# A change to a kernel

A Trainium2 kernel in raw Bass. Each change is traced through the code before it is run; then its result is given, and at the end why.

## The inputs

From the reference program:

~~~python
D_MODEL = 2048
BATCH = 1
SEQ = 256
DEPTH = 1
N_Q_HEADS = 16
N_KV_HEADS = 4
Q_GROUP = N_Q_HEADS // N_KV_HEADS
HEAD_DIM = 128
WINDOW = 128
BLOCK = 128
ATTN_WIDTH = N_Q_HEADS * HEAD_DIM
KV_WIDTH = N_KV_HEADS * HEAD_DIM
SSM_WIDTH = D_MODEL // 2
SSM_GROUP = 16
SSM_GROUPS = SSM_WIDTH // SSM_GROUP
SSM_STATE = 64
DT_MIN = 1e-3
DT_MAX = 1e-1
PEER_HEADS = 8
N_KEYS = 128
N_EXPERTS = N_KEYS * N_KEYS
PEER_QDIM = 256
PEER_HALF = PEER_QDIM // 2
PEER_TOPK = 16
PEER_TOKEN_BLOCK = 128
RMS_EPS = 1e-6
IN_WIDTH = ATTN_WIDTH + 2 * KV_WIDTH + SSM_WIDTH + 2 * D_MODEL
IN_SPLITS = (ATTN_WIDTH, ATTN_WIDTH + KV_WIDTH, ATTN_WIDTH + 2 * KV_WIDTH,
             ATTN_WIDTH + 2 * KV_WIDTH + SSM_WIDTH,
             ATTN_WIDTH + 2 * KV_WIDTH + SSM_WIDTH + D_MODEL)
MIX_WIDTH = D_MODEL
ATTN_WIDTH_2 = MIX_WIDTH // 2
REC_WIDTH = MIX_WIDTH - ATTN_WIDTH_2
N_ATTN_HEADS = 8
V_HEAD_DIM = ATTN_WIDTH_2 // N_ATTN_HEADS
QK_NOPE_DIM = 128
QK_ROPE_DIM = 64
Q_BLOCK = 128
def setup_inputs(seed=0):
    out = dict(first_inputs(seed))
    for name, value in second_inputs(seed + 1).items():
        if name != "x":
            out[name + "_2"] = value
    return out
def setup_inputs(seed=0):
    import zlib
    import numpy as np
    out = dict(_drawn_inputs(seed))
    spreads = {}
    factors = {'mix_norm_g': 3.569,
     'q_norm_g': 6.414,
     'k_norm_g': 6.442,
     'attn_sink': 3.943,
     'ssm_a_re': 64.0,
     'q_norm_g_2': 2.703,
     'k_head_norm_g_2': 2.68,
     'b_rgate_2': 6.192,
     'b_igate_2': 2.901,
     'ffn_norm_g_2': 7.547,
     'ssm_b_re': 2.902,
     'ssm_b_im': 2.893,
     'ssm_c_re': 2.805,
     'ssm_c_im': 2.923,
     'ffn_norm_g': 4.398,
     'conv_b_2': 3.257,
     'attn_out_norm_g_2': 2.903,
     'rec_out_norm_g_2': 2.909}
    for name, (base, spread) in spreads.items():
        noise = np.random.default_rng([zlib.crc32(name.encode()), seed]).standard_normal(out[name].shape)
        drawn = base * np.exp(spread * noise) if base else spread * noise
        out[name] = __import__('jax').numpy.asarray(drawn.astype(out[name].dtype))
    for name, factor in factors.items():
        out[name] = (out[name] * factor).astype(out[name].dtype)
    return out
~~~

## The kernel

This version passes the check below. Parts that the changes do not touch are left out, as marked.

~~~python
from contextlib import ExitStack
import numpy as np
import concourse.bass as bass
from concourse import mybir
F32 = mybir.dt.float32
I32 = mybir.dt.int32
U32 = mybir.dt.uint32
ALU = mybir.AluOpType
ACT = mybir.ActivationFunctionType
AX = mybir.AxisListType.X
ds = bass.ds
P = 128
T = 256
NT = T // P
D = 2048
KD = D // P
SLOTS = 8
SLOT = 2048
KS = 4
# ... lines 20 to 24 left out
GQ = NQ // NKV
# ... lines 26 to 30 left out
TOK_G = P // TOPK
GRP = P // TOK_G
RING = 8
GATHERS = 2 * UNITS * TOPK
DENSE = 32
DENSE_E = DENSE * NKEY
# ... lines 37 to 52 left out
class Steps:
    def __init__(self, eng, sem):
        self.eng, self.sem, self.n = eng, sem, 0
    def add(self, ins):
        ins.then_inc(self.sem, 1)
        self.n += 1
        return self.n
    def wait(self, upto=None):
        upto = self.n if upto is None else upto
        if upto:
            self.eng.wait_ge(self.sem, upto)
    def link(self, ins):
        self.add(ins)
        self.wait()
    def clear(self):
        self.wait()
        self.eng.sem_clear(self.sem)
        self.n = 0
def down_place(u, k):
    return TOPK + (u - 1) * 2 * TOPK + 2 * k + 1 if u else k
def up_place(u, g):
    return TOPK + u * 2 * TOPK + 2 * g if u < UNITS - 1 else GATHERS - TOPK + g
def quarter_at(n):
# ... lines 76 to 83 stand in the diff
    return min(max(n - FIRST_UP, 0) * 4 // 3, 4 * DENSE)
def two_blocks(nc, a, out):
    ctx = ExitStack()
    with ctx:
        def sb(name, cols, dt=F32):
            return ctx.enter_context(nc.sbuf_tensor(name, [P, cols], dt))
        def sem(name):
            return ctx.enter_context(nc.semaphore(name))
        wring = sb("wring", SLOTS * SLOT)
        big = sb("big", SLOTS * SLOT)
        xs = sb("xs", NT * D)
        hs = sb("hs", NT * D)
        ht = sb("ht", KD * T)
        sc = sb("sc", 7168)
        cn = sb("cn", 912)
        wslot = wring[:, :].rearrange("p (s c) -> p s c", s=SLOTS)
        gslot = big[:, :].rearrange("p (s c) -> p s c", s=SLOTS)
        x = xs[:, :].rearrange("p (t c) -> p t c", t=NT)
        h = hs[:, :].rearrange("p (t c) -> p t c", t=NT)
        hT = ht[:, :].rearrange("p (k n) -> p k n", k=KD)
        uT = hs[:, 0:2048].rearrange("p (k n) -> p k n", k=SSM_K)
        yT = hs[:, 2048:4096].rearrange("p (k n) -> p k n", k=SSM_K)
        proj = big[:, 0:14336].rearrange("p (t c) -> p t c", t=NT)
        C_K, C_V, C_GA, C_GB = 2048, 2560, 3072, 5120
        ident = cn[:, 0:128]
# ... lines 109 to 124 left out
        psum = [ctx.enter_context(nc.psum_tensor(f"bank{i}", [P, 512], F32)) for i in range(8)]
# ... lines 126 to 184 left out
        sk_done = sem("key_scores_done")
        sk_evac = sem("key_scores_evacuated")
        topk_v = sem("topk_values")
        topk_e = sem("topk_exp")
        stage_ready = sem("indices_ready")
        spread_ready = sem("indices_spread")
        turned = sem("indices_turned")
        stage_t_ready = sem("indices_by_row_ready")
        row_full = [sem(f"row_full{b}") for b in range(RING)]
        dots_done = sem("expert_dots")
        up_used = sem("up_rows_used")
        gelu_ready = sem("gelu_ready")
        wrep_ready = sem("weights_spread")
        v_done = sem("weights_turned")
        stat_ready = sem("weight_blocks_ready")
        acc_used = sem("row_sums_used")
        sdn_full = [sem(f"dense_down_full{b}") for b in range(2)]
        sdn_used = sem("dense_down_used")
        sup_full = [sem(f"dense_up_full{b}") for b in range(2)]
        sup_used = sem("dense_up_used")
        dd_evac = sem("dense_down_evacuated")
        du_evac = sem("dense_up_evacuated")
# ... lines 207 to 212 stand in the diff
        x_dense = sem("x_with_dense_experts")
        out_done = sem("out_done")
        par_loaded = sem("par_loaded")
        par_t = sem("par_transposed")
        par_ready = sem("par_ready")
        rope_loaded = sem("rope_loaded")
        inv_ready = sem("inv_freq_ready")
        ang_ready = sem("angles_ready")
        trig_ready = sem("trig_ready")
        c_msq = sem("latent_msq")
        c_rms = sem("latent_rms")
        c_ready = sem("latents_normed")
        gates_loaded = sem("gates_loaded")
        xc_ready = sem("conv_ready")
        gate_mm = sem("gate_products")
        gate_act = sem("gates_activated")
        lru_act = sem("lru_activated")
        lru_dve = sem("lru_elementwise")
        lam_act = sem("lambda_exp")
        lam_dve = sem("lambda_decay")
        qk2_msq = sem("qk2_msq")
        qk2_rms = sem("qk2_rms")
# ... lines 235 to 272 left out
        rot = big[:, 15104:16128].rearrange("p (i c n) -> p i c n", i=2, c=2)
        pw = [sc[0:64, i * 128:(i + 1) * 128] for i in range(14)]
        step2 = sc[0:64, 1800:1802]
        (rQK, rSQ, rGQ, rQT, rVN, rDI, rS, rPT, rSM) = cut(0, [1280, 1280, 640, 1280, 256, 512, 768, 512, 64])
        qk = sc[:, rQK[0]:rQK[1]].rearrange("p (t j c) -> p t j c", t=NT, j=GQ + 1)
        qk_sq = sc[:, rSQ[0]:rSQ[1]]
        g_qk = sc[:, rGQ[0]:rGQ[1]].rearrange("p (j c) -> p j c", j=GQ + 1)
        qkT = sc[:, rQT[0]:rQT[1]].rearrange("p (j n) -> p j n", j=GQ + 1)
        v_sb = sc[:, rVN[0]:rVN[1]].rearrange("p (t c) -> p t c", t=NT)
        dist = sc[:, rDI[0]:rDI[1]].rearrange("p (t n) -> p t n", t=NT)
        NB = 3
        prob = sc[:, rS[0]:rS[1]].rearrange("p (i n) -> p i n", i=NB)
        probT = sc[:, rPT[0]:rPT[1]].rearrange("p (i k n) -> p i k n", i=2, k=NT)
        sm = sc[:, rSM[0]:rSM[1]]
        nmax_u, sum_u, sink_u = ([sm[:, 20 + NB * n + i:21 + NB * n + i] for i in range(NB)] for n in range(3))
        glu_sg = big[:, 14336:15360].rearrange("p (t c) -> p t c", t=NT)
        q_bank, k_bank, pt_bank, o_bank = tb, mb[0], tb[0], tb[1]
        UA = NT * GQ
        pqT = big[:, 0:4096].rearrange("p (k n) -> p k n", k=KD)
        key_n = big[:, 4096:6144].rearrange("p (h s c) -> p h s c", h=PH, s=2)
        keyT = big[:, 6144:8192].rearrange("p (j c) -> p j c", j=KD)
        kscore = wring[:, 8192:12288]
        dense_w = wring[:, 0:DENSE * T].rearrange("p (r n) -> p r n", r=DENSE)
# ... lines 296 to 301 stand in the diff
                                  256, 768, 768, 1024, 2048])
        assert rDO[1] <= 7168
        sub = lambda r: sc[:, r[0]:r[1]]
        usub = lambda r: sc[:, r[0]:r[1]].bitcast(U32)
        d_idx, u_idx, gate_m = usub(rDI2), usub(rUI), sub(rGM)
        tok_sel = sub(rTM).rearrange("p (t a n) -> p t a n", t=NT, a=3)
        selT = sub(rSL).rearrange("p (t a n) -> p t a n", t=NT, a=3)
        w_blocks = sub(rBL).rearrange("p (b g c) -> p b g c", b=2, g=GRP)
        dot_out = sub(rDO)
        acc_bank, dense_out, turn_bank, gate_bank = psum[0:4], psum[4:6], psum[6], psum[7]
        c2 = big[:, 0:2 * W_C].rearrange("p (t c) -> p t c", t=NT)
        xrT = big[:, 1664:3712].rearrange("p (k n) -> p k n", k=8)
        ygT = big[:, 3712:5760].rearrange("p (k n) -> p k n", k=8)
        q2 = big[:, 5760:8832].rearrange("p (t h c) -> p t h c", t=NT, h=NH2)
        kv2 = big[:, 8832:12928].rearrange("p (t h c) -> p t h c", t=NT, h=NH2)
        cT = big[:, 12928:14464].rearrange("p (k n) -> p k n", k=6)
        g_cq, g_ckv = big[:, 14464:14976], big[:, 14976:15232]
        g_qh, g_kh = big[:, 15232:15424], big[:, 15424:15616]
        pos_f, inv_freq = big[:, 15616:15618], big[:, 15618:15650]
        ang = big[:, 15650:15778].rearrange("p (j t c) -> p j t c", j=2, t=NT)
        rnd = big[:, 15778:15906].rearrange("p (j t c) -> p j t c", j=2, t=NT)
        trig = big[:, 15906:16034].rearrange("p (j t c) -> p j t c", j=2, t=NT)
        krr = big[:, 16034:16162].rearrange("p (t c) -> p t c", t=NT)
# ... lines 325 to 369 left out
        def _(sp):
# ... lines 371 to 376 left out
            def fill_round(w, r, col):
                for b in range(SLOTS):
                    k = (b % 4) * KS
                    fill(b, w[:, k:k + KS, ds(col + (b // 4) * 512, 512)], r)
# ... lines 381 to 398 left out
            def dense_experts(layer, r_pq, down_t, up_t):
                for r in range(DENSE):
                    b, n = r % 2, layer * DENSE + r
# ... lines 402 to 406 left out
                for m in range(DENSE):
                    b, n = m % 2, layer * DENSE + m
                    if m < 2:
                        sp.wait_ge(sdn_used, (layer + 1) * DENSE)
# ... lines 411 to 413 left out
                sp.wait_ge(sup_used, DENSE * (layer + 1))
# ... lines 415 to 443 left out
        def _(pool):
            st = Steps(pool, pls)
            st.add(pool.memset(ident, 0.0))
# ... lines 447 to 450 left out
            st.add(pool.affine_select(out=ident, in_=ident, compare_op=ALU.not_equal, fill=1.0, base=0,
# ... lines 452 to 482 left out
            def slot_free(layer, m):
# ... lines 484 to 488 left out
                elif m >= GATHERS - TOPK:
                    pool.wait_ge(up_used, layer * UNITS * GRP + m - (GATHERS - TOPK) + (UNITS - 1) * GRP + 1)
                elif (m - TOPK) % 2 == 0:
                    pool.wait_ge(up_used, layer * UNITS * GRP + (m - TOPK) // 2 + 1)
# ... lines 493 to 500 left out
            def gathers(layer, down, up):
                base = layer * UNITS
                for u in range(UNITS + 1):
                    for k in range(TOPK):
                        if u:
                            if k == 0:
                                pool.wait_ge(stage_t_ready, base + u)
                            i = (u - 1) * GRP + k
# ... lines 509 to 531 left out
        def _(pe):
            def dense_slot(b, r, lhs, used, kt=KD, w_cols=512):
                g, per = b // 4, kt // KS
                if b % per == 0 and used is not None:
                    pe.wait_ge(pair_evac[g if per == 4 else (b // 2) % 2], used)
                pair = g if per == 4 else (b // 2) % 2
                pe.wait_ge(wfull[b], r * 16 + 16)
                for kk in range(KS):
                    k = (b % per) * KS + kk
                    for t in range(NT):
                        mm = pe.matmul(dense_bank[2 * pair + t][:, 0:w_cols], lhs[:, k, t * P:(t + 1) * P],
                                       wslot[:, b, kk * w_cols:(kk + 1) * w_cols], start=(k == 0),
                                       stop=(k == kt - 1))
                mm.then_inc(wused[b], 1)
            def dense_slot_T(b, r, rhs, used):
                g = b // 4
                if b % 4 == 0 and used is not None:
                    pe.wait_ge(pair_evac[g], used)
                pe.wait_ge(wfull[b], r * 16 + 16)
                for kk in range(KS):
                    k = (b % 4) * KS + kk
                    for c in range(4):
                        mm = pe.matmul(dense_bank[2 * g + c // 2][:, (c % 2) * T:(c % 2 + 1) * T],
                                       wslot[:, b, kk * 512 + c * P:kk * 512 + (c + 1) * P], rhs[:, k, :],
                                       start=(k == 0 and c % 2 == 0), stop=(k == KD - 1), skip_group_check=True)
                mm.then_inc(wused[b], 1)
            batches = [0]
            def transpose_tiles(src, ready, level):
                for t in range(NT):
                    pe.wait_ge(ready, level + t + 1)
                    for kk in range(4):
# ... lines 563 to 565 left out
                        for j in range(4):
                            c = (kk * 4 + j) * P
                            tr = pe.transpose(tb[n % 2][:, j * P:(j + 1) * P], src[:, t, c:c + P], ident)
                        tr.then_inc(tb_filled, 1)
# ... lines 570 to 580 left out
            for j, w in enumerate((6, 7, 8, 9)):
                tr = pe.transpose(tb[0][:, j * 64:(j + 1) * 64], pw[w], ident[0:64, 0:64])
            tr.then_inc(sp_t, 1)
            def b_times_u(k, m):
                pe.wait_ge(bu_used, k * 8 + 2 * m + 2)
                for part in range(2):
                    for s in (2 * m, 2 * m + 1):
                        q, d = q_and_d(s)
                        rows = slice(32 * q, 32 * q + 32)
                        mm = pe.matmul(mb[s % 2][:, part * T:(part + 1) * T], b_t[rows, d, part, :],
                                       uT[rows, k, :], start=(part == 0),
                                       stop=True, skip_group_check=True)
                        if part == 1:
                            mm.then_inc(bu_done, 1)
            def c_times_states(k, m):
# ... lines 596 to 598 left out
                for n in range(2):
                    for s in (2 * m, 2 * m + 1):
                        q, d = q_and_d(s)
                        mm = pe.matmul(tb[1][32 * q:32 * q + 32, 0:T], c_p[:, n, d, q, :], states[s % 2][:, 1 - n, :],
                                       start=(d == 0 and n == 0), stop=(d == 1 and n == 1), skip_group_check=True)
                mm.then_inc(y_done, 1)
            def ssm_tile(k, r, slots):
# ... lines 606 to 608 left out
                for j in range(4):
                    tr = pe.transpose(mb[0][:, j * P:(j + 1) * P],
                                      c_st[:, j // 2, j % 2].rearrange("p u n -> p (u n)"), ident)
                tr.then_inc(ct_done, 1)
                pe.wait_ge(bpad_ready, k * 4 + 4)
                pe.wait_ge(bt_evac, k + 1)
                for d in range(2):
                    for part in range(2):
                        j = d * 2 + part
                        tr = pe.transpose(tb[0][:, j * P:(j + 1) * P],
                                          b_pad[:, d, part].rearrange("p q f c -> p (q f c)"), ident)
                tr.then_inc(bt_done, 1)
# ... lines 621 to 638 left out
            def glu_part(b, r, used, kk):
# ... lines 640 to 645 left out
                for t in range(NT):
                    mm = pe.matmul(dense_bank[2 * pair + t][:, :], yT[:, k, t * P:(t + 1) * P],
                                   wslot[:, b, kk * 512:(kk + 1) * 512], start=(k == 0), stop=(k == SSM_K - 1))
                if kk == KS - 1:
                    mm.then_inc(wused[b], 1)
            def attention_head(j, b0, r, used):
# ... lines 652 to 654 left out
                for t in range(NT):
                    pe.wait_ge(qk_ready, j + 1)
                    for i in range(GQ):
                        tr = pe.transpose(q_bank[t][:, i * P:(i + 1) * P], qk[:, t, i, :], ident)
                    tr.then_inc(qk_t, 1)
                for t in range(NT):
                    tr = pe.transpose(k_bank[:, t * P:(t + 1) * P], qk[:, t, GQ, :], ident)
                tr.then_inc(qk_t, 1)
# ... lines 663 to 667 left out
                def p_times_v(u):
                    pe.wait_ge(pt_evac, j * UA + u + 1)
                    pe.wait_ge(o_evac, j * UA + u + 2)
                    for n in range(NT):
                        mm = pe.matmul(o_bank[:, 0:P], v_sb[:, n, :],
                                       probT[:, u % 2, n, :], start=(n == 0), stop=(n == NT - 1))
                    mm.then_inc(o_done, 1)
# ... lines 675 to 677 left out
                for u in range(UA):
# ... lines 679 to 682 left out
                    for n in range(NT):
                        tr = pe.transpose(pt_bank[:, n * P:(n + 1) * P],
                                          prob[:, u % NB, n * P:(n + 1) * P], ident)
                    tr.then_inc(pt_done, 1)
# ... lines 687 to 704 left out
            def peer_scores(layer, r_pq, b_pq):
# ... lines 706 to 711 left out
                for n in range(4):
                    if n >= 2:
                        pe.wait_ge(keys_evac, 4 * layer + n - 1)
                    for j in range(4):
                        i = n * 4 + j
                        tr = pe.transpose(tb[n % 2][:, j * P:(j + 1) * P], key_n[:, i // 2, i % 2, :], ident)
                    tr.then_inc(keys_t, 1)
# ... lines 719 to 721 left out
                for n in range(8):
                    if n >= 2:
                        pe.wait_ge(sk_evac, 8 * layer + n - 1)
                    for j in range(4):
                        t, i = n // 4, (n % 4) * 4 + j
                        mm = pe.matmul(mb[n % 2][:, j * P:(j + 1) * P], pqT[:, i, t * P:(t + 1) * P],
                                       keyT[:, i, :], start=True, stop=True)
                    mm.then_inc(sk_done, 1)
            def down_quarter(layer, i):
                r, part = divmod(i, 4)
                bank = dense_out[r // 2 % 2]
                if part == 0:
                    pe.wait_ge(sdn_full[r % 2], 16 * (layer * (DENSE // 2) + r // 2 + 1))
                    if r % 2 == 0 and r >= 4:
                        pe.wait_ge(dd_evac, layer * (DENSE // 2) + r // 2 - 1)
                for k in range(4 * part, 4 * part + 4):
                    mm = pe.matmul(bank[:, (r % 2) * T:(r % 2 + 1) * T], sdn[:, r % 2, k * P:(k + 1) * P], hT[:, k, :],
                                   start=(k == 0), stop=(k == KD - 1), skip_group_check=True)
                if part == 3:
                    mm.then_inc(sdn_used, 1)
            def up_part(layer, i):
                c, r = divmod(i, DENSE)
                m = i // 4
                if i == 0:
                    pe.wait_ge(dd_evac, (layer + 1) * (DENSE // 2))
                    pe.wait_ge(gate_evac, (layer + 1) * GRP)
                if r == 0 and c:
                    pe.wait_ge(du_evac, 8 * layer + 2 * c)
                if r % 4 == 0:
                    pe.wait_ge(sup_full[m % 2], 16 * (layer * (DENSE // 2) + m // 2 + 1))
                for t in range(NT):
                    mm = pe.matmul(dense_out[t][:, :], dense_w[:, r, t * P:(t + 1) * P], sup[:, m % 2, r % 4, :],
                                   start=(r == 0), stop=(r == DENSE - 1))
                if r % 4 == 3:
                    mm.then_inc(sup_used, 1)
            def turn_indices(n):
                pe.wait_ge(spread_ready, n + 1)
                pe.matmul(turn_bank[:, 0:GRP], sub(rCA)[:, 0:P], tok_div, start=True, stop=True).then_inc(turned, 1)
            def turn_weights(n):
                pe.wait_ge(wrep_ready, n + 1)
                pe.matmul(turn_bank[:, GRP:2 * GRP], sub(rWR), tok_div, start=True, stop=True).then_inc(v_done, 1)
            def turn_selections(layer, t):
                pe.wait_ge(stage_t_ready, layer * UNITS + (t + 1) * PH)
                if t:
                    pe.wait_ge(gate_evac, layer * GRP + GRP // 2)
                for j in range(3):
# ... lines 768 to 783 stand in the diff
                    pe.wait_ge(stat_ready, layer * UNITS + u + 1)
                if u == PH and g % 4 == 0:
                    pe.wait_ge(acc_used, 32 * layer + 4 * (j + 1))
                pe.wait_ge(row_full[m % RING], 16 * (layer * (GATHERS // RING) + m // RING + 1))
                for q in range(4):
                    mm = pe.matmul(acc_bank[j][32 * q:32 * q + 32, :], w_blocks[:, u % 2, g, :],
                                   gslot[:, m % RING, q * 512:(q + 1) * 512], start=(u % PH == 0 and g % 4 == 0),
                                   stop=(u % PH == PH - 1 and g % 4 == 3), skip_group_check=True)
                mm.then_inc(up_used, 1)
            def expert_products(layer):
                base = layer * UNITS
                pe.wait_ge(sk_evac, 8 * (layer + 1))
                for i in range(quarter_at(0)):
                    down_quarter(layer, i)
                turn_indices(base)
                for u in range(UNITS + 1):
                    for g in range(GRP):
# ... lines 801 to 806 stand in the diff
                            turn_indices(base + 2 * u + 1 + g // 8)
                        if n in (70, 131):
                            turn_selections(layer, int(n == 131))
                        if u:
                            row_sums(layer, u - 1, g)
                        for i in range(quarter_at(n), quarter_at(n + 1)):
                            down_quarter(layer, i)
                        for i in range(up_part_at(n), up_part_at(n + 1)):
                            up_part(layer, i)
            peer_scores(0, R_PQ, B_PQ)
            expert_products(0)
            def lru_gates():
                pe.wait_ge(gates_loaded, 32)
                pe.wait_ge(xc_ready, 1)
                for hh in range(NH2):
                    if hh >= 2:
                        pe.wait_ge(gate_act, 2 * (hh - 1))
                    for g in range(2):
                        mm = pe.matmul(mb[hh % 2][:, g * T:(g + 1) * T], w_gates[:, g, hh, :], xcT[:, hh, :],
                                       start=(g == 0), stop=True, skip_group_check=True)
                    mm.then_inc(gate_mm, 1)
            pe.wait_ge(par_loaded, 16 * 7)
            pe.transpose(mb[0][:, 0:80], par_rows, ident[0:80, 0:80]).then_inc(par_t, 1)
# ... lines 830 to 840 left out
            for t in range(NT):
                for n_tr, lo in ((4, 0), (2, 4)):
                    n = batches[0]
                    pe.wait_ge(tb_evac, n - 1)
                    for j in range(n_tr):
                        tr = pe.transpose(tb[n % 2][:, j * P:(j + 1) * P],
                                          c2[:, t, (lo + j) * P:(lo + j + 1) * P], ident)
                    tr.then_inc(tb_filled, 1)
                    batches[0] += 1
            pe.wait_ge(tb_evac, batches[0])
            for b in range(7):
# ... lines 852 to 855 left out
                for k in range(kt):
                    for t in range(NT):
                        mm = pe.matmul(dense_bank[2 * pair + t][:, :], cT[:, lo + k, t * P:(t + 1) * P],
                                       wslot[:, b, k * 512:(k + 1) * 512], start=(k == 0), stop=(k == kt - 1))
                mm.then_inc(wused[b], 1)
            pe.sem_inc(wused[7], 1)
            def branch_sums(sq, n):
                pe.wait_ge(sq_ready, n)
                for t in range(NT):
                    for k in range(8):
                        mm = pe.matmul(mb[0][:, t:t + 1], k3(sq)[:, k, t * P:(t + 1) * P], ones_c,
                                       start=(k == 0), stop=(k == 7), skip_group_check=True)
                mm.then_inc(sums_done, 1)
# ... lines 869 to 876 left out
            with pe.Fori(0, NH2 // 2) as i2:
                for e in range(2):
# ... lines 879 to 881 left out
                    for bank, rows, src in ((dense_bank[2], P, head_n[e]), (dense_bank[3], ROPE, head_r[e])):
                        for n in range(4):
                            tr = pe.transpose(bank[0:rows, n * P:(n + 1) * P], src[:, n // 2, n % 2, :], ident)
                    tr.then_inc(hd_t, 1)
                for e in range(2):
# ... lines 887 to 889 left out
                    for t, (lo, hi) in enumerate(tile_keys):
                        for part, src in enumerate((headT_n[e], headT_r[e])):
                            mm = pe.matmul(mb[e][:, lo:hi], src[:, 0, t * P:(t + 1) * P], src[:, 1, 0:hi - lo],
                                           start=(t == 0 and part == 0), stop=(part == 1), skip_group_check=True)
                    mm.then_inc(s2_done, 1)
                for e in range(2):
                    j = i2 * 2 + e
                    pe.wait_ge(p2_ready, j + 1)
                    for n in range(3):
                        tr = pe.transpose(tb[e][:, n * P:(n + 1) * P], prob2[e][:, n * P:(n + 1) * P], ident)
                    tr.then_inc(pt2_done, 1)
                for e in range(2):
# ... lines 902 to 904 left out
                    for n, (t, key) in enumerate(((0, 0), (1, 0), (1, 1))):
                        mm = pe.matmul(dense_bank[e][:, t * P:(t + 1) * P], head_v[e][:, key, :],
                                       prob2T[e][:, n * P:(n + 1) * P], start=(n == 0), stop=(n != 1),
                                       skip_group_check=True)
                    mm.then_inc(o2_done, 1)
# ... lines 910 to 918 left out
        def _(act):
# ... lines 920 to 925 left out
            def evac_tiles():
                for t in range(NT):
                    for kk in range(4):
                        n = batches[0]
                        act.wait_ge(tb_filled, n + 1)
                        act.activation(hT[:, kk * 4:(kk + 1) * 4, t * P:(t + 1) * P],
                                       tb[n % 2][:, :].rearrange("p (k n) -> p k n", k=4),
                                       ACT.Copy).then_inc(tb_evac, 1)
# ... lines 934 to 965 left out
            for g in range(2):
                act.wait_ge(wused[4 * g + 3], R_U + 1)
                for c in range(2):
                    act.activation(uT[:, 4 * g + 2 * c:4 * g + 2 * c + 2, :],
                                   dense_bank[2 * g + c][:, :].rearrange("p (k n) -> p k n", k=2),
                                   ACT.Copy).then_inc(pair_evac[g], 1)
            def dense_evac(r, g, dest, col, n=512):
                act.wait_ge(wused[4 * g + 3], r + 1)
                for t in range(NT):
                    act.activation(dest[:, t, ds(col, n)], dense_bank[2 * g + t][:, 0:n],
                                   ACT.Copy).then_inc(pair_evac[g], 1)
            def ssm_tile(k, i, groups):
                act.wait_ge(bt_done, k + 2)
                act.wait_ge(bu_done, k * 8 + 2)
                act.activation(b_t.rearrange("p d a n -> p (d a n)"), tb[0][:, :], ACT.Copy).then_inc(bt_evac, 1)
# ... lines 981 to 1001 left out
            def gate_sigmoid(col):
                for t in range(NT):
                    act.activation(proj[:, t, col:col + D], proj[:, t, col:col + D], ACT.Sigmoid).then_inc(gate_sig, 1)
            act.wait_ge(pair_evac[1], 2 * B_GLU)
            gate_sigmoid(C_GB)
            def attention_head(j, g, r, used):
                act.wait_ge(o_evac, j * UA + 2)
                act.activation(qk[:, :, 0:GQ, :].rearrange("p t j c -> p t (j c)"), proj[:, :, ds(j * 512, 512)],
                               ACT.Copy).then_inc(qk_copied, 1)
                act.activation(qk[:, :, GQ, :], proj[:, :, ds(j * HD + C_K, HD)], ACT.Copy).then_inc(qk_copied, 1)
                act.activation(v_sb, proj[:, :, ds(j * HD + C_V, HD)], ACT.Copy).then_inc(qk_copied, 1)
                act.wait_ge(qk_msq, j + 1)
                act.activation(sm[:, 10:20], sm[:, 0:10], ACT.Sqrt).then_inc(qk_rms, 1)
                for t in range(NT):
                    act.wait_ge(qk_t, j * 3 + t + 1)
                    act.activation(qkT[:, 0:GQ, t * P:(t + 1) * P], q_bank[t][:, :].rearrange("p (j n) -> p j n", j=GQ),
                                   ACT.Copy).then_inc(qk_tevac, 1)
                act.wait_ge(qk_t, j * 3 + 3)
                act.activation(qkT[:, GQ, :], k_bank[:, 0:T], ACT.Copy).then_inc(qk_tevac, 1)
# ... lines 1021 to 1028 left out
                for u in range(UA):
# ... lines 1030 to 1033 left out
                    act.activation(probT[:, u % 2].rearrange("p k n -> p (k n)"),
                                   pt_bank[:, 0:T], ACT.Copy).then_inc(pt_evac, 1)
# ... lines 1036 to 1044 left out
            def peer_head(layer, g, keys, r_pq, gain_after):
                act.wait_ge(x_ready, gain_after)
                act.dma_start(gain, g.partition_broadcast(P)).then_inc(gain_loaded, 16)
                for s in range(2):
                    act.dma_start(key_n[:, :, s, :], keys[s].rearrange("h k d -> k h d")).then_inc(keys_loaded, 16)
                norm_rms(1 + 2 * layer)
                evac_tiles()
                with act.Fori(0, 2) as i:
                    for g in range(2):
                        act.wait_ge(wused[4 * g + 3], i + r_pq + 1)
                        for c in range(2):
                            act.activation(pqT[:, ds(i * 8 + 4 * g + 2 * c, 2), :],
                                           dense_bank[2 * g + c][:, :].rearrange("p (k n) -> p k n", k=2),
                                           ACT.Copy).then_inc(pair_evac[g], 1)
                for n in range(4):
                    act.wait_ge(keys_t, 4 * layer + n + 1)
                    act.activation(keyT[:, n * 4:(n + 1) * 4, :].rearrange("p j c -> p (j c)"), tb[n % 2][:, :],
                                   ACT.Copy).then_inc(keys_evac, 1)
                for n in range(8):
                    act.wait_ge(sk_done, 8 * layer + n + 1)
                    act.activation(kscore[:, n * 512:(n + 1) * 512], mb[n % 2][:, :], ACT.Copy).then_inc(sk_evac, 1)
            def peer_soft(u, b):
                act.wait_ge(topk_v, u + 1)
                act.activation(sub(rGT)[:, b * TOPK:(b + 1) * TOPK], sub(rTP)[:, b * TOPK:(b + 1) * TOPK], ACT.Exp,
                               bias=sub(rSS)[:, b:b + 1], accum_out=sub(rSS)[:, 2 + b:3 + b]).then_inc(topk_e, 1)
            def dense_gelu(layer, p):
# ... lines 1071 to 1076 stand in the diff
                               ACT.Gelu).then_inc(gelu_ready, 1)
            def peer_units(layer):
                base = layer * UNITS
                peer_soft(base, 0)
                for u in range(UNITS):
                    for k in range(TOPK):
                        n, ahead = u * TOPK + k, 2 * u + 1 + k // 8
                        if k % 8 == 4 and ahead < UNITS:
# ... lines 1085 to 1090 stand in the diff
            act.wait_ge(x_ready, 16)
            act.dma_start(gain, a["mix_norm_g_2"][0].partition_broadcast(P)).then_inc(gain_loaded, 16)
            rows = 0
            for name in ("conv_w_2", "conv_b_2", "b_rgate_2", "b_igate_2", "lru_lambda_2", "attn_out_norm_g_2",
                         "rec_out_norm_g_2"):
                src = (a[name][0].rearrange("j (k p) -> (j k) p", p=P) if name == "conv_w_2"
                       else a[name][0].rearrange("(k p) -> k p", p=P))
                n = src.shape[0]
                act.dma_start(par_rows[rows:rows + n, :], src).then_inc(par_loaded, 16)
                rows += n
            for dst, name in ((g_cq, "q_norm_g_2"), (g_ckv, "kv_norm_g_2"), (g_qh, "q_head_norm_g_2"),
                              (g_kh, "k_head_norm_g_2")):
                act.dma_start(dst, a[name][0].partition_broadcast(P)).then_inc(rope_loaded, 16)
            act.dma_start(pos_i, a["positions_2"][0].rearrange("(t p) -> p t", p=P),
                          allow_slow_non_contiguous=True).then_inc(rope_loaded, 16)
            norm_rms(2)
            evac_tiles()
            for g, name in enumerate(("w_rgate_2", "w_igate_2")):
                act.dma_start(w_gates[:, g], a[name][0].rearrange("h i j -> i h j")).then_inc(gates_loaded, 16)
            act.wait_ge(ang_ready, 1)
            act.activation(trig, ang, ACT.Sin, scale=TWO_PI_BELOW).then_inc(trig_ready, 1)
            act.wait_ge(par_ready, 1)
            act.activation(lp[:, 0:8], lam, ACT.Abs).then_inc(lam_act, 1)
# ... lines 1114 to 1120 left out
            def evac_T(r, g, dst):
                act.wait_ge(wused[4 * g + 3], r + 1)
                for c in range(2):
                    act.activation(dst[:, 4 * g + 2 * c:4 * g + 2 * c + 2, :],
                                   dense_bank[2 * g + c][:, :].rearrange("p (k n) -> p k n", k=2),
                                   ACT.Copy).then_inc(pair_evac[g], 1)
# ... lines 1127 to 1129 left out
            for hh in range(NH2):
                act.wait_ge(gate_mm, hh + 1)
                for g, (dst, bias) in enumerate(((rr_g, b_rg), (ii_g, b_ig))):
# ... lines 1133 to 1144 left out
            for t in range(NT):
                for n_tr, lo in ((4, 0), (2, 4)):
                    n = batches[0]
                    act.wait_ge(tb_filled, n + 1)
                    act.activation(cT[:, lo:lo + n_tr, t * P:(t + 1) * P],
                                   tb[n % 2][:, 0:n_tr * P].rearrange("p (k n) -> p k n", k=n_tr),
                                   ACT.Copy).then_inc(tb_evac, 1)
# ... lines 1152 to 1158 left out
            def up_evac(b):
                act.wait_ge(wused[b], R_MID + 1)
                dst, col = (q2f, b * 512) if b < 3 else (kv2f, (b - 3) * 512)
                for t in range(NT):
                    act.activation(dst[:, t, col:col + 512], dense_bank[2 * (b % 2) + t][:, :],
                                   ACT.Copy).then_inc(pair_evac[b % 2], 1)
# ... lines 1165 to 1179 left out
            with act.Fori(0, NH2 // 2) as i2:
                for e in range(2):
# ... lines 1182 to 1184 left out
                    for dst, src in ((head_n[e][:, 0], q2[:, :, hj, 0:NOPE]), (head_n[e][:, 1], kn2[:, :, hj, :]),
                                     (head_r[e][:, 0], qr2[:, :, hj, :]), (head_r[e][:, 1], krh[:, :, hj, :]),
                                     (head_v[e], kv2[:, :, hj, NOPE:2 * NOPE])):
                        act.activation(dst, src.rearrange("p t h c -> p t (h c)"), ACT.Copy).then_inc(hd_copied, 1)
                for e in range(2):
                    j = i2 * 2 + e
                    act.wait_ge(hd_t, j + 1)
                    act.activation(headT_n[e].rearrange("p j n -> p (j n)"), dense_bank[2][:, :],
                                   ACT.Copy).then_inc(hd_tevac, 1)
                    act.activation(headT_r[e].rearrange("p j n -> p (j n)"), dense_bank[3][0:ROPE, :],
                                   ACT.Copy).then_inc(hd_tevac, 1)
                for e in range(2):
                    j = i2 * 2 + e
                    act.wait_ge(nm2_ready, j + 3)
                    for t, (lo, hi) in enumerate(tile_keys):
                        act.activation(prob2[e][:, lo:hi], prob2[e][:, lo:hi], ACT.Exp, bias=att[e][0][:, t:t + 1],
                                       accum_out=att[e][1][:, t:t + 1]).then_inc(p2_exp, 1)
                for e in range(2):
                    j = i2 * 2 + e
                    act.wait_ge(pt2_done, j + 1)
                    act.activation(prob2T[e], tb[e][:, 0:W_S], ACT.Copy).then_inc(pt2_evac, 1)
# ... lines 1206 to 1210 left out
        def _(v):
# ... lines 1212 to 1344 left out
            st.add(v.tensor_reduce(tok_mod, ident.rearrange("p (g i) -> p i g", i=TOK_G), AX, ALU.add))
            st.add(v.tensor_reduce(tok_div, ident.rearrange("p (g i) -> p g i", i=TOK_G), AX, ALU.add))
            st.add(v.tensor_reduce(row_a, ident.rearrange("p (i k) -> p i k", k=TOPK), AX, ALU.add))
# ... lines 1348 to 1501 left out
            def collect(unit, u):
                v.wait_ge(turned, unit + 1)
                v.tensor_copy(u_idx[:, u * GRP:(u + 1) * GRP], turn_bank[:, 0:GRP]).then_inc(stage_t_ready, 1)
# ... lines 1505 to 1521 left out
            def weight_blocks(n, u):
                if n >= 2:
                    v.wait_ge(up_used, (n - 1) * GRP)
                v.wait_ge(v_done, n + 1)
                v.tensor_tensor(
                    w_blocks[:, u % 2].rearrange("p (q r) c -> p q r c", q=4),
                    turn_bank[:, GRP:2 * GRP].rearrange("p (q r) -> p q r", q=4).unsqueeze(3)
                    .broadcast_to([P, 4, 4, 32]),
                    col_mask.unsqueeze(1).broadcast_to([P, 4, 4, 32]), ALU.mult).then_inc(stat_ready, 1)
            def add_row_sums(layer, t, j):
                rows = slice(32 * j, 32 * j + 32)
                v.wait_ge(up_used, (layer * UNITS + t * PH + PH - 1) * GRP + 4 * j + 4)
                for q in range(4):
                    xc = x[rows, t, q * 512:(q + 1) * 512]
                    v.tensor_tensor(xc, acc_bank[j][32 * q:32 * q + 32, :], xc, ALU.add).then_inc(acc_used, 1)
                v.wait_ge(acc_used, 4 * (layer * 8 + t * 4 + j + 1))
                v.sem_inc(x_rows, 4)
            def add_dense(layer, c):
                v.wait_ge(sup_used, layer * DENSE + (c + 1) * (DENSE // 4))
                for t in range(NT):
                    xc = x[:, t, c * 512:(c + 1) * 512]
                    v.tensor_tensor(xc, dense_out[t][:, :], xc, ALU.add).then_inc(du_evac, 1)
                v.wait_ge(du_evac, 8 * layer + 2 * c + 2)
                v.sem_inc(x_dense, 2)
            def take_selections(layer, t):
                v.wait_ge(sel_done, layer * NT + t + 1)
                v.tensor_copy(selT[:, t].rearrange("p a n -> p (a n)"), gate_bank[:, 0:3 * P]).then_inc(sel_ready, 1)
            def one_hots(layer, hb):
                n = layer * NT * GATE_N + hb
                t, c = hb // GATE_N, hb % GATE_N * GATE_T
# ... lines 1552 to 1565 stand in the diff
                v.tensor_tensor(w, gate_bank[:, 0:16 * DENSE].rearrange("p (n r) -> p n r", r=DENSE), w,
                                ALU.mult).then_inc(gate_evac, 1)
            def peer_units(layer):
                base = layer * UNITS
                v.wait_ge(sk_evac, 8 * layer + 1)
                v.wait_ge(h_ready, 4 * (layer + 1))
                choose_keys(0, 0)
                choose_keys(0, 1)
                choose_pairs(0)
                decode(base, 0)
                collect(base, 0)
                v.wait_ge(sk_evac, 8 * (layer + 1))
                for u in range(UNITS + 1):
                    for k in range(TOPK):
                        n = u * TOPK + k
                        if u < UNITS:
                            row_dot(layer, u, k)
                        if u and k == 0:
                            weight_blocks(base + u - 1, u - 1)
                        ahead, part = 2 * u + 1 + k // 8, k % 8
                        if ahead < UNITS:
                            if part in (0, 2):
                                choose_keys(ahead, part // 2)
                            elif part == 4:
                                choose_pairs(ahead)
                            elif part == 6:
                                decode(base + ahead, ahead)
                        if part == 0 and n and ahead - 1 < UNITS:
# ... lines 1594 to 1600 stand in the diff
                            one_hots(layer, gate_batch_at(n))
                        if u in (PH, UNITS) and k % 4 == 0 and k:
                            add_row_sums(layer, u // PH - 1, k // 4 - 1)
                        if u == PH + 1 and k == 0:
                            add_row_sums(layer, 0, 3)
                        for c in range(4):
                            if up_part_at(n - 1) < DENSE * (c + 1) <= up_part_at(n):
                                add_dense(layer, c)
                    if u < UNITS:
                        spread_weights(base + u, u)
                    st.clear()
                add_row_sums(layer, 1, 3)
                v.wait_ge(x_rows, 32 * (layer + 1))
                v.wait_ge(x_dense, 8 * (layer + 1))
            norm(1)
            peer_units(0)
            v.sem_inc(x_ready, 8)
            norm(2)
            v.wait_ge(rope_loaded, 16 * 5)
            v.wait_ge(inv_ready, 1)
            st.link(v.tensor_copy(pos_f, pos_i))
            a0, a1, n0 = ang[:, 0], ang[:, 1], rnd[:, 0]
# ... lines 1623 to 1652 left out
            for t in range(NT):
                for g, (lo, hi) in enumerate(((0, Q_LORA), (Q_LORA, Q_LORA + KV_LORA))):
# ... lines 1655 to 1665 left out
            for t in range(NT):
                for g, (lo, hi) in enumerate(((0, Q_LORA), (Q_LORA, Q_LORA + KV_LORA))):
# ... lines 1668 to 1773 left out
            with v.Fori(0, NH2 // 2) as i2:
                for e in range(2):
# ... lines 1776 to 1778 left out
                    for t, (lo, hi) in enumerate(tile_keys):
                        ins = v.tensor_reduce(att[e][0][:, t:t + 1], prob2[e][:, lo:hi], AX, ALU.max, negate=True)
                    ins.then_inc(nm2_ready, 1)
                for e in range(2):
# ... lines 1783 to 1785 left out
                    for t, (lo, hi) in enumerate(tile_keys):
# ... lines 1787 to 1809 left out
def kernel(**inputs):
# ... lines 1811 to 1814 left out
    for tail, down, up in (("", "peer_down", "peer_up"), ("_2", "peer_u_2", "peer_v_2")):
        d, u = (given[name][0, :DENSE_E] for name in (down, up))
        given["dense_down" + tail] = np.ascontiguousarray(
            d.reshape(DENSE, NKEY, KD, P).transpose(0, 3, 2, 1)).reshape(DENSE, P, D)
        given["dense_up" + tail] = np.ascontiguousarray(
            u.reshape(DENSE // 4, 4, NKEY, 4, 512).transpose(3, 0, 2, 1, 4)).reshape(DENSE, P, D)
# ... lines 1821 to 1829 left out
~~~

## The check

Each version is built for the chip and then run in the instruction-level simulator with its race detector on. The run must end, and the outputs must be finite and agree with the reference within bounds. A version can fail by a data race, a semaphore race, a deadlock, NaN or inf, wrong values, a read of memory that it has not written, or a refusal by the build. The simulator fills memory that was never written with NaN and refuses most reads of bytes that still belong to an earlier tile.

## Change 1, to the kernel above

~~~diff
--- before.py
+++ after.py
@@ -76,8 +76,8 @@
     return min(4 + n * 3 // 2, 4 * DENSE)
 GATE_T = 8
 GATE_N = P // GATE_T
-GATE_AT = {first + i * 5 // 2: t * GATE_N + i for t, first in enumerate((88, 134)) for i in range(GATE_N)}
-FIRST_UP = 172
+GATE_AT = {88 + i * 5 // 2: i for i in range(GATE_N)} | {134 + 2 * i: GATE_N + i for i in range(GATE_N)}
+FIRST_UP = 168
 def gate_batch_at(n):
     return GATE_AT.get(n)
 def up_part_at(n):
@@ -207,6 +207,8 @@
         sel_done = sem("selections_transposed")
         sel_ready = sem("selections_ready")
         hot_ready = sem("one_hots_ready")
+        hot_mm = sem("dense_gates_multiplied")
+        gate_copied = sem("dense_gates_copied")
         gate_done = sem("dense_gates_done")
         gate_evac = sem("dense_gates_evacuated")
         x_rows = sem("x_with_gathered_experts")
@@ -296,6 +298,7 @@
         sdn = wring[:, 12288:16384].rearrange("p (b c) -> p b c", b=2)
         sup = wring[:, 12288:16384].rearrange("p (b r c) -> p b r c", b=2, r=4)
         hot_b = wring[:, 8192:8192 + GATE_T * P].rearrange("p (n c) -> p n c", n=GATE_T)
+        gate_sb = wring[:, 9472:9984]
         hot_a = wring[:, 9216:9216 + GATE_T * DENSE].rearrange("p (n c) -> p n c", n=GATE_T)
         (rW2, rCA, rCB, rV, rIF, rTP, rPF, rIU, rPU, rP2, rIX, rIM, rGT, rSS, rAC, rGE, rWT, rWR, rDI2, rUI, rGM, rTM,
          rSL, rBL, rDO) = cut(0, [256, 256, 256, 32, 32, 32, 32, 32, 16, 32, 16, 16, 32, 8, 32, 32, 16, 128, 256, 256,
@@ -768,16 +771,27 @@
                     tr = pe.transpose(gate_bank[:, j * P:(j + 1) * P], tok_sel[:, t, j, :], ident)
                 tr.then_inc(sel_done, 1)
             def dense_gates(layer, hb):
-                n, per = layer * NT * GATE_N + hb, 16 // GATE_T
+                n, bank = layer * NT * GATE_N + hb, dense_out[hb // 2 % 2]
                 pe.wait_ge(hot_ready, n + 1)
+                if hb == 0:
+                    pe.wait_ge(dd_evac, (layer + 1) * (DENSE // 2))
                 if hb % GATE_N == 0:
                     pe.wait_ge(sel_ready, layer * NT + hb // GATE_N + 1)
-                if n and n % per == 0:
-                    pe.wait_ge(gate_evac, n // per)
+                if hb % 2 == 0 and n >= 4:
+                    pe.wait_ge(gate_copied, n // 2 - 1)
                 for j in range(GATE_T):
-                    c = (hb % per * GATE_T + j) * DENSE
-                    mm = pe.matmul(gate_bank[:, c:c + DENSE], hot_b[:, j, :], hot_a[:, j, :], start=True, stop=True)
-                mm.then_inc(gate_done, 1)
+                    q, col = j % 4, (hb % 2 * 2 + j // 4) * P
+                    mm = pe.matmul(bank[32 * q:32 * q + 32, col:col + P], hot_a[:, j, :], hot_b[:, j, :], start=True,
+                                   stop=True, skip_group_check=True)
+                mm.then_inc(hot_mm, 1)
+            def turn_gates(layer, b):
+                n = layer * GRP + b
+                pe.wait_ge(gate_copied, n + 1)
+                if n:
+                    pe.wait_ge(gate_evac, n)
+                for j in range(4):
+                    tr = pe.transpose(gate_bank[:, j * P:(j + 1) * P], gate_sb[:, j * P:(j + 1) * P], ident)
+                tr.then_inc(gate_done, 1)
             def row_sums(layer, u, g):
                 m, j = up_place(u, g), g // 4
                 if g == 0:
@@ -801,6 +815,8 @@
                         n = u * GRP + g
                         if u and g == 0:
                             turn_weights(base + u - 1)
+                        if gate_batch_at(n - 1) is not None and gate_batch_at(n - 1) % 2:
+                            turn_gates(layer, gate_batch_at(n - 1) // 2)
                         if gate_batch_at(n) is not None:
                             dense_gates(layer, gate_batch_at(n))
                         if g % 8 == 7 and 2 * u + 1 + g // 8 < UNITS:
@@ -1071,6 +1087,12 @@
                 act.wait_ge(sdn_used, layer * DENSE + 2 * p + 2)
                 act.activation(dense_w[:, 2 * p:2 * p + 2, :].rearrange("p r n -> p (r n)"), dense_out[p % 2][:, :],
                                ACT.Gelu).then_inc(dd_evac, 1)
+            def copy_gates(layer, b):
+                n = layer * GRP + b
+                act.wait_ge(hot_mm, 2 * n + 2)
+                if n:
+                    act.wait_ge(gate_done, n)
+                act.activation(gate_sb, dense_out[b % 2][:, :], ACT.Copy).then_inc(gate_copied, 1)
             def row_gelu(n, b):
                 act.wait_ge(dots_done, (n + 1) * TOPK)
                 act.activation(sub(rGE)[:, b * TOPK:(b + 1) * TOPK], sub(rAC)[:, b * TOPK:(b + 1) * TOPK],
@@ -1085,6 +1107,8 @@
                             peer_soft(base + ahead, ahead % 2)
                         for p in range(max(quarter_at(n - 2), 0) // 8, max(quarter_at(n - 1), 0) // 8):
                             dense_gelu(layer, p)
+                        if gate_batch_at(n) is not None and gate_batch_at(n) % 2:
+                            copy_gates(layer, gate_batch_at(n) // 2)
                     row_gelu(base + u, u % 2)
             peer_head(0, a["ffn_norm_g"][0], (a["peer_sub_keys_1"][0], a["peer_sub_keys_2"][0]), R_PQ, 8)
             peer_units(0)
@@ -1552,14 +1576,14 @@
                 i1, i2, gate = (selT[:, t, j, c:c + GATE_T].unsqueeze(2) for j in range(3))
                 v.wait_ge(sel_ready, layer * NT + t + 1)
                 if n:
-                    v.wait_ge(gate_done, n)
+                    v.wait_ge(hot_mm, n)
                 st.add(v.tensor_tensor(hot_a, i1.broadcast_to([P, GATE_T, DENSE]),
                                        iota_t[:, 0:DENSE].unsqueeze(1).broadcast_to([P, GATE_T, DENSE]), ALU.is_equal))
                 st.link(v.tensor_tensor(hot_b, i2.broadcast_to([P, GATE_T, P]),
                                         iota_t[:, 0:P].unsqueeze(1).broadcast_to([P, GATE_T, P]), ALU.is_equal))
                 v.tensor_tensor(hot_a, hot_a, gate.broadcast_to([P, GATE_T, DENSE]), ALU.mult).then_inc(hot_ready, 1)
             def take_gates(layer, b):
-                v.wait_ge(gate_done, 16 // GATE_T * (layer * GRP + b + 1))
+                v.wait_ge(gate_done, layer * GRP + b + 1)
                 if b == 0:
                     v.wait_ge(dd_evac, (layer + 1) * (DENSE // 2))
                 w = dense_w[:, :, b * 16:(b + 1) * 16].rearrange("p r n -> p n r")
@@ -1594,7 +1618,7 @@
                             collect(base + ahead - 1, ahead - 1)
                         if n in (71, 132):
                             take_selections(layer, int(n == 132))
-                        hb = gate_batch_at(n - 1)
+                        hb = gate_batch_at(n - 2)
                         if hb is not None and hb % (16 // GATE_T) == 16 // GATE_T - 1:
                             take_gates(layer, hb // (16 // GATE_T))
                         if gate_batch_at(n) is not None:
~~~

### Trace

1. Hunks in order.
- `GATE_AT`, `FIRST_UP`: tile 0 keeps 88 + i*5//2, tile 1 becomes 134 + 2i, up parts start at 168 instead of 172.
- Two semaphores: `hot_mm`, `gate_copied`.
- `gate_sb`: a view of `wring` columns 9472:9984.
- `dense_gates`: output moves from `gate_bank` (psum[7]) to `dense_out` (psum[4:6]) in four 32-partition quadrants, operands swapped, `hot_mm` incremented.
- `turn_gates`: PE transposes `gate_sb` into `gate_bank`, increments `gate_done`.
- PE loop: `turn_gates` one step after an odd batch.
- ACT: `copy_gates` copies `dense_out[b % 2]` to `gate_sb`, called at the odd batch's own step.
- Vector: `one_hots` waits `hot_mm`, `take_gates` waits `gate_done` once per batch pair, called at n-2.

2. Sizes and schedule. The steps fit GRP = 16, PH = 8, UNITS = 16. Tile 0 batches fall at 88, 90, 93, 95, ..., 123, 125; tile 1 at 134, 136, ..., 164. The dict keys are distinct, so 32 batches remain. Odd batches sit at 90, 95, ..., 125, then 136, 140, ..., 164. `is not None` handles batch 0 properly.

3. Does `gate_sb` overlap a live buffer? `dense_w` ends at 8192, `hot_b` takes 8192:9216, `hot_a` 9216:9472, `gate_sb` 9472:9984, `sdn`/`sup` start at 12288. `kscore` is 8192:12288. ACT writes its 512-column pieces n = 0..7, and PE takes `t = n // 4`, so 8192:10240 holds tile 0 scores. Units 0..7 belong to tile 0; `ahead = 2u+1+k//8` reaches 7 at u = 3 (n at most 63). The first `copy_gates` is at 90. It waits `hot_mm`, behind `hot_ready` from Vector after later `st.clear()` calls, so the reads of tile 0 scores are finished. Some aliases are in left-out lines and are not judged.

4. Who uses `gate_sb` next? The SP fills wait `sup_used, DENSE * (layer + 1)`; the up parts follow all `turn_gates` on PE. In the next layer `kscore` is written behind `sk_done`, also later on PE. MATMULs complete in program order per the Trainium skill's TensorE page, so those reads are over.

5. Layout. Stationary `hot_a[:, j, :]` is [128, 32], moving `hot_b[:, j, :]` is [128, 128], output [32, 128] at partitions 32*(j%4), columns (hb%2*2 + j//4)*128. For hb = 1, j = 6: rows 64:96, columns 384:512. The transpose of block 3 puts it at `gate_bank` columns 384 + 64 + r = 448 + r. `take_gates` reads `(n r)`, token 14 at 14*32 = 448. The general sum is 4*(2*(hb%2) + j//4) + j%4 = 8*(hb%2) + j, the right token. Partitions after the transpose are the 128 keys of `hot_b`, as in the old form. For j = 0..7 over two batches all 16 quadrant-by-block cells are written, so ACT's full-bank read finds no unwritten cell.

6. Do the `start=True` flags damage anything? Each cell gets one matmul, with no accumulation; the flag clears bits, not data, as the Trainium skill's PSUM page says. Every matmul spans 128 input rows, so no two row tiles write one bank. Quadrant outputs with 32 columns are legal positions. The transposes take 128x128 fp32 with `ident`, also whole cells.

7. Does `dense_out` still carry down products at 88? `quarter_at(n) = min(4 + n*3//2, 128)` reaches 128 at n = 83, so PE issues the last quarter at step 82. ACT's last `dense_gelu` is at 84. Batch 0 waits `dd_evac, (layer + 1) * 16`, which covers both banks.

8. Bank reuse among batches. For pair N = n//2, `gate_copied >= N - 1` means copies 0..N-2 are complete. n = 4: N = 2, wait 1, copy 0 has freed bank 0. n = 30: wait 14, copy 13 has freed bank 1. Layer-one n = 32 and 34 wait 15 and 16, already met, with `dd_evac` guarding the down products. Pair N+1 uses the other bank while ACT reads pair N, so no same-bank access occurs. ACT reads only after `hot_mm >= 2N + 2`, both halves.

9. `gate_sb` and `gate_bank` handshakes. Copy n waits `gate_done, n`: transposes 0..n-1 have read it. Transpose n waits `gate_copied, n + 1` and `gate_evac, n`: Vector has read all previous contents. `take_gates` b waits `layer*GRP + b + 1`, one increment per transpose group. The last in layer 0 is 16. Each semaphore has a single incrementing engine.

10. `gate_bank` is also the target of `turn_selections`, at 70 and 131. Tile 1 waits `gate_evac` 8; batch 15 is at 125, its turn at 126, its take at 127. `turn_gates(8)` at 137 might overwrite selections Vector is copying, but PE waited `sel_ready` 2 at hb 16 (n = 134), behind Vector's copy at 132. For tile 0, hb 0 waits `sel_ready` 1.

11. `one_hots` n waits `hot_mm, n`: all prior products have read `hot_a` and `hot_b`. That is the same meaning as the old `gate_done`, now on the right counter.

12. Deadlock, first trip: Vector 90 gives hot_ready 2; PE 90 gives `hot_mm` 2; ACT 90 copies; PE 91 turns; Vector 92 takes. PE reaches 91 needing, among other things, weight blocks of unit 4 and earlier gathers. Boundary trip, batch 3 at 95: ACT's copy stands before `row_gelu(5)`. It needs Vector 95 and PE 95, neither needing gelu 5. Then Vector spreads unit 5, PE 96 does `turn_weights` before `turn_gates(1)`, and Vector 97 takes. Batches 21 and 29 at 144 and 160: PE `turn_weights` first needs the previous unit's gelu, which ACT issues before its copy in the new unit.

13. Does Vector at 136 or 140 hang in `add_row_sums`? It waits for row sums g = 7 or 11, PE steps 135 and 139. PE 137 needs ACT's copy, which needs PE 136 and `hot_ready` 18; Vector issues `one_hots(17)` before `add_row_sums` in step 136. PE 138 needs Vector 138, whose take needs PE 137. No cycle.

14. Up parts: i = 0 at PE 168 waits `gate_evac` 16, given by Vector at 166 after PE 165 and ACT 164. That wait also shows `dense_out` copied and `dense_w` complete. Part 32 at PE 192 waits `du_evac` 2 from Vector's `add_dense(0)` at 192; PE first issues `turn_weights` and `row_sums(11, 0)`, whose blocks Vector makes earlier in that step. Crossings at 216, 240 and 264 lie within 271.

15. Weighing: no fault followed. The riskiest access is PE's reuse of `dense_out` against ACT's reads; it is closed by `pe.wait_ge(gate_copied, n // 2 - 1)` together with the `dd_evac` wait. The remaining doubt is a hidden alias of columns 9472:9984. The forecast is a pass.

Verdict before the run: it passes the check (chance of passing: 87 in 100).

### Result

The version passed the check. It also gave the right result on a Trainium2 chip.

## Why change 1 passed

A near version failed with a data race:

~~~text
PsumBankConflict: PSUM bank conflict (core 0): Activation READ(bank6) and the earlier PE WRITE(bank6) both use PSUM bank 6, partitions 0-31, and nothing orders them: the earlier instruction is PE instruction #4325 and engine Activation is only synchronized with PE instructions through #4323.
Prior Instruction I-9998 :  PE Matmult out=[dt.float32@bank6_set+256:[[512, 128], [1, 256]]] in=[dt.float32@hs_set+2048:[[4096, 128], [1, 256]], dt.float32@hs_set+1024:[[4096, 128], [1, 128]]] start_tensor_calc=False stop_tensor_calc=True tile_size=(128, 128) tile_position=(0, 0)  update:S[gate_products]++1
[cut]
~~~

From that version to this one:

~~~diff
--- before.py
+++ after.py
@@ -208,5 +208,5 @@
         sel_ready = sem("selections_ready")
         hot_ready = sem("one_hots_ready")
-        gate_mm = sem("dense_gates_multiplied")
+        hot_mm = sem("dense_gates_multiplied")
         gate_copied = sem("dense_gates_copied")
         gate_done = sem("dense_gates_done")
@@ -784,5 +784,5 @@
                     mm = pe.matmul(bank[32 * q:32 * q + 32, col:col + P], hot_a[:, j, :], hot_b[:, j, :], start=True,
                                    stop=True, skip_group_check=True)
-                mm.then_inc(gate_mm, 1)
+                mm.then_inc(hot_mm, 1)
             def turn_gates(layer, b):
                 n = layer * GRP + b
@@ -1090,5 +1090,5 @@
             def copy_gates(layer, b):
                 n = layer * GRP + b
-                act.wait_ge(gate_mm, 2 * n + 2)
+                act.wait_ge(hot_mm, 2 * n + 2)
                 if n:
                     act.wait_ge(gate_done, n)
@@ -1577,5 +1577,5 @@
                 v.wait_ge(sel_ready, layer * NT + t + 1)
                 if n:
-                    v.wait_ge(gate_mm, n)
+                    v.wait_ge(hot_mm, n)
                 st.add(v.tensor_tensor(hot_a, i1.broadcast_to([P, GATE_T, DENSE]),
                                        iota_t[:, 0:DENSE].unsqueeze(1).broadcast_to([P, GATE_T, DENSE]), ALU.is_equal))
~~~

The place where it could most easily have broken is the name of the new counter. `gate_mm` already belongs to the second block. There, `lru_gates` ends each head with `mm.then_inc(gate_mm, 1)`, and ACT waits `act.wait_ge(gate_mm, hh + 1)` before it reads `mb[hh % 2]`.

The near version assigned `gate_mm = sem("dense_gates_multiplied")`. The later printed line `gate_mm = sem("gate_products")` binds the name again, and the message prints `update:S[gate_products]++1`. The nested functions look the name up when they run, so the dense-gate products then counted on that semaphore too.

Layer 0 alone adds 32 increments. That already meets every wait of `hh + 1` for the eight heads, so ACT no longer waits for the gate product. The PE write at `bank6_set+256` with `start_tensor_calc=False` fits the `g=1` product of a head. ACT was ordered only through PE #4323, while this write is #4325.

The rule comes from the message: two engines on one PSUM bank and quadrant must be ordered. The Trainium skill's PSUM page states the same hazard.

`hot_mm = sem("dense_gates_multiplied")` gives the dense gates their own count and leaves `gate_mm` counting only `lru_gates`. Within the new path, `pe.wait_ge(gate_copied, n // 2 - 1)` and the `dd_evac` wait guard `dense_out`.

The trace in hindsight. The forecast was right. Steps 7 to 10 and 12 to 14 decided it: they close bank reuse, the handshakes and the cycles, and their step numbers recount correctly. 

The trace did not test whether the new semaphore names were already used elsewhere. Step 1 lists `hot_mm` and `gate_copied`, and step 9 checks only "a single incrementing engine". The near version would have met that same test, since PE makes both sets of increments, so this real risk stayed open.

Step 2 takes `UNITS` as 16 from a line left out. Step 3 left hidden aliases of columns 9472:9984 open; the pass shows no harm from one in this run.

To carry over. When a change adds a semaphore in a function with many nested closures, search the whole function for other bindings and uses of its name: a later rebinding merges two counts, and small absolute waits are then met too early.
